# A change to a kernel

A Trainium2 kernel in raw Bass for eight cores. Each change is traced through the code before it is run; then its result is given, and at the end why.

## The inputs

From the reference program:

~~~python
D_MODEL = 1024
BATCH = 16
SEQ = 2048
DEPTH = 1
MLA_HEADS = 8
MLA_Q_RANK = 384
MLA_KV_RANK = 256
MLA_NOPE = 64
MLA_ROPE = 32
MLA_V = 64
MLA_WIDTH = MLA_HEADS * MLA_V
ROPE_THETA = 10000.0
Q_BLOCK = 128
GLA_HEADS = 4
GLA_HEAD_K = 64
GLA_HEAD_V = 128
GLA_DK = GLA_HEADS * GLA_HEAD_K
GLA_DV = GLA_HEADS * GLA_HEAD_V
GLA_GATE_RANK = 16
GLA_GATE_NORMALIZER = 16.0
GLA_CHUNK = 64
PLE_DIM = 256
EPS = 1e-6
IN_SPLITS = (
    MLA_Q_RANK,
    MLA_KV_RANK,
    MLA_ROPE,
    MLA_WIDTH,
    GLA_DK,
    GLA_DK,
    GLA_DV,
    GLA_GATE_RANK,
    GLA_DV,
    D_MODEL,
    D_MODEL,
)
IN_WIDTH = sum(IN_SPLITS)
def setup_inputs(seed: int = 0) -> dict:
    key = jax.random.key(seed)
    ks = jax.random.split(key, 24)
    f32 = jnp.float32
    def w(k, shape, fan_in):
        return jax.random.normal(k, shape, f32) * (fan_in ** -0.5)
    def gain(k, shape):
        return 1.0 + 0.02 * jax.random.normal(k, shape, f32)
    x = jax.random.normal(ks[0], (BATCH, SEQ, D_MODEL), f32)
    p = jax.random.normal(ks[1], (DEPTH, BATCH, SEQ, PLE_DIM), f32)
    offs = jax.random.randint(ks[2], (BATCH, 1), 0, 4096, dtype=jnp.int32)
    positions = offs + jnp.arange(SEQ, dtype=jnp.int32)[None, :]
    return {
        'x': x,
        'p': p,
        'positions': positions,
        'norm_in_g': gain(ks[3], (DEPTH, D_MODEL)),
        'w_in': w(ks[4], (DEPTH, D_MODEL, IN_WIDTH), D_MODEL),
        'q_norm_g': gain(ks[5], (DEPTH, MLA_Q_RANK)),
        'w_uq': w(ks[6], (DEPTH, MLA_Q_RANK, MLA_HEADS * (MLA_NOPE + MLA_ROPE)), MLA_Q_RANK),
        'kv_norm_g': gain(ks[7], (DEPTH, MLA_KV_RANK)),
        'w_ukv': w(ks[8], (DEPTH, MLA_KV_RANK, MLA_HEADS * (MLA_NOPE + MLA_V)), MLA_KV_RANK),
        'w_gk_up': w(ks[9], (DEPTH, GLA_GATE_RANK, GLA_DK), GLA_GATE_RANK),
        'b_gk': 0.1 * jax.random.normal(ks[10], (DEPTH, GLA_DK), f32),
        'gla_norm_g': gain(ks[11], (DEPTH, GLA_HEAD_V)),
        'w_mla_br': w(ks[12], (DEPTH, MLA_WIDTH, D_MODEL), MLA_WIDTH),
        'w_gla_br': w(ks[13], (DEPTH, GLA_DV, D_MODEL), GLA_DV),
        'w_out': w(ks[14], (DEPTH, D_MODEL, D_MODEL), D_MODEL),
        'w_ple': w(ks[15], (DEPTH, PLE_DIM, D_MODEL), PLE_DIM),
        'ple_norm_g': gain(ks[16], (DEPTH, D_MODEL)),
        'ple_gate_norm_g': gain(ks[17], (DEPTH, D_MODEL)),
        'w_ple_gate': w(ks[18], (DEPTH, D_MODEL, D_MODEL), D_MODEL),
        'final_norm_g': gain(ks[19], (D_MODEL,)),
    }
~~~

## The kernel

This version passes the check below. Parts that the changes do not touch are left out, as marked.

~~~python
import contextlib
import numpy as np
import concourse.bass as bass
import concourse.mybir as mybir
from concourse.bass_utils import run_bass_kernel_spmd
F32 = mybir.dt.float32
BF16 = mybir.dt.bfloat16
I32 = mybir.dt.int32
AF = mybir.ActivationFunctionType
ALU = mybir.AluOpType
NCORES = 8
SEQ = 2048
D = 1024
# ... lines 14 to 19 left out
    def mark(self, *key, by=1):
        self.total += by
        self.values[key] = self.total
        return self.sem, by
    def at(self, *key):
        return self.sem, self.known[key] if self.known is not None else 1
def _program(known):
# ... lines 27 to 30 left out
    pin = din("p", [2 * SEQ, 256])
# ... lines 32 to 54 left out
    def signal(name):
        if name not in signals:
            sem = top.enter_context(nc.semaphore("s_" + name))
            signals[name] = Signal(sem, None if known is None else known[0][name])
        return signals[name]
# ... lines 60 to 64 left out
    with top:
# ... lines 66 to 71 left out
        ident = sb(top, "ident", [128, 128], BF16)
# ... lines 73 to 75 left out
        big = top.enter_context(nc.psum_tensor("ps", [128, 8, 512], F32))
        ps = [big[:, b, :] for b in range(8)]
        tpv = ps[0].bitcast(BF16)
        kchunks = lambda w: w.rearrange("(c p) n -> p c n", p=128)
        wi = kchunks(w_in)
        SCALE = float(96 ** -0.5)
        cst_in, gc_in = signal("cst_in"), signal("gc_in")
        const_ready = signal("const_ready")
        with nc.Block() as block:
# ... lines 85 to 91 left out
            def _(dve):
                dve.wait_ge(*cst_in.at(0))
                dve.tensor_copy(out=ident[:], in_=cst[:, C_ID:C_ID + 128]).then_inc(*const_ready.mark("ident"))
                for h in range(4):
                    dve.tensor_copy(out=tri[:, h, :], in_=cst[:, C_TRI:C_TRI + 128]).then_inc(*const_ready.mark("tri", h))
                dve.wait_ge(*const_ready.at("ident"))
                dve.tensor_scalar(out=never, in0=cst[:, C_TRI:C_TRI + 128], scalar1=-1.0, scalar2=1e9,
                                  op0=ALU.add, op1=ALU.mult).then_inc(*const_ready.mark("never"))
# ... lines 100 to 111 left out
        def pass_M(wreg, g_early):
# ... lines 113 to 153 left out
            with contextlib.ExitStack() as st_:
# ... lines 155 to 163 left out
                late = h_first[:].rearrange("p c n -> p (c n)").bitcast(F32)
                xt = [sb(st_, "xt%d" % i, [128, D], F32) for i in range(2)] + [late[:, 0:D], late[:, D:2 * D]]
# ... lines 166 to 182 left out
                st = sb(st_, "stM", [128, 12], F32)
                powc = sb(st_, "powcM", [128, 2], F32)
                w_at = {n: signal("M_in_" + n) for n in ("wMa", "wMb", "wkr", "wuq", "wkk", "wkv", "gin")}
                x_in = [signal("M_x_in%d" % i) for i in range(4)]
# ... lines 187 to 193 left out
                turned, hT_full = signal("M_turned"), signal("M_hT_full")
# ... lines 195 to 222 left out
                def tensor(pe):
                    rot = [0]
                    free = {b: [] for b in range(8)}
                    def hold(b, *until):
                        for sem, v in free[b]:
                            pe.wait_ge(sem, v)
                        free[b] = list(until)
# ... lines 230 to 243 left out
                    def unit(b, u):
                        kind, c = u
                        if kind == "T":
# ... lines 247 to 249 left out
                            for k in range(8):
                                ins = pe.transpose(out=tp[:, k * 128:(k + 1) * 128], in_=hn[c][:, k * 128:(k + 1) * 128], identity=ident[:])
                                if k == 7:
                                    ins.then_inc(*turned.mark(b, c))
# ... lines 254 to 355 left out
                def sync(sp):
                    def load(b, t):
                        if b:
                            sp.wait_ge(*normed.at(b - 1, t))
                        tok = 512 * b + 128 * t
                        sp.dma_start(out=xt[t][:, :], in_=x[tok:tok + 128, :]).then_inc(*x_in[t].mark(b, t, by=16))
# ... lines 362 to 402 left out
                def gpsimd(pool):
                    def norm(b, t):
# ... lines 405 to 407 left out
                        pool.tensor_tensor(out=st[:, 4 + t:5 + t], in0=st[:, t:t + 1], in1=powc[:, 0:1], op=ALU.add).then_inc(*ms_eps.mark(b, t))
                        pool.wait_ge(*ms_eps.at(b, t))
                        pool.tensor_tensor(out=st[:, 8 + t:9 + t], in0=st[:, 4 + t:5 + t], in1=powc[:, 1:2], op=ALU.pow).then_inc(*rstd.mark(b, t))
                    def after(b, u):
                        if next_tile(b, u) is not None and b + 1 < 8:
                            norm(b + 1, next_tile(b, u))
                        elif u == ("R", 0):
# ... lines 415 to 419 left out
                            pool.tensor_tensor(out=kr[32:48, :], in0=low[32:48, 2, :], in1=low[32:48, 3, :], op=ALU.add).then_inc(*kr_rot.mark(b, 1))
                            pool.wait_ge(*kr_rot.at(b, 1))
                        elif u == ("X", 1):
# ... lines 423 to 426 left out
                            pool.tensor_tensor(out=qr[:, 1, :], in0=low[:, 2, :], in1=low[:, 3, :], op=ALU.add).then_inc(*q_rot.mark(b, 1))
                    def pair_end(b, i):
                        pool.wait_ge(*den_rc.at(b, i))
                        pool.tensor_tensor(out=dn[:], in0=dn[:], in1=sg[b % 2][:, (1 + i) % 4, :], op=ALU.mult).then_inc(*den_sg.mark(b, i))
# ... lines 431 to 434 left out
                        pool.tensor_tensor(out=ua[:, i, :], in0=oc[:], in1=dn[:], op=ALU.mult).then_inc(*ua_done.mark(b, i))
# ... lines 436 to 466 left out
                def scalar(act):
                    def stats(b, t):
                        act.wait_ge(*x_in[t].at(b, t))
                        if b:
                            act.wait_ge(*turned.at(b - 1, t))
                            act.wait_ge(*rstd.at(b - 1, t))
                        act.activation(out=hn[t][:], in_=xt[t][:, :], func=AF.Square, scale=1.0 / 32,
                                       accum_out=st[:, t:t + 1]).then_inc(*sumsq.mark(b, t))
                    def angles(b):
# ... lines 476 to 478 left out
                        act.activation(out=cs[:], in_=cs[:], func=AF.Sin, scale=TWO_PI).then_inc(*trig.mark(b))
                    def after(b, u):
# ... lines 481 to 483 left out
                        if kind in ("L", "K"):
# ... lines 485 to 490 left out
                            act.activation(out=sq[:, n, :], in_=low[:, n, :], func=AF.Square).then_inc(*low_sq.mark(b, *u))
                        elif kind == "S":
# ... lines 493 to 497 left out
                            act.activation(out=rq[:], in_=ps[bank[b, u]][:], func=AF.Ln, scale=1.0 / (256 if c else 384), bias=EPS).then_inc(*low_ln.mark(b, c))
                            act.wait_ge(*low_ln.at(b, c))
                            act.activation(out=rq[:], in_=rq[:], func=AF.Exp, scale=-0.5).then_inc(*low_rs.mark(b, c))
# ... lines 501 to 509 left out
                    def pair_end(b, i):
# ... lines 511 to 516 left out
                        act.activation(out=dn[:], in_=dn[:], func=AF.Exp, scale=-1.0).then_inc(*den_rc.mark(b, i))
                    def weights(f):
# ... lines 519 to 523 left out
                        act.activation(out=pT[f % 3][:, :, c0:512], in_=big[:, score_bank(f):score_bank(f) + 2, c0:512], func=AF.Exp,
                                       scale=SCALE).then_inc(*prob.mark(f))
# ... lines 526 to 541 left out
                def vector(dve):
                    def norm(b, t):
# ... lines 544 to 546 left out
                        dve.scalar_tensor_tensor(out=hn[t][:], in0=xt[t][:, :], scalar=st[:, 8 + t:9 + t], in1=gin_bc[:],
                                                 op0=ALU.mult, op1=ALU.mult).then_inc(*normed.mark(b, t))
                    def angles(b):
# ... lines 550 to 553 left out
                        dve.tensor_scalar(out=rev, in0=posi[:], scalar1=freq, scalar2=None, op0=ALU.mult).then_inc(*ang.mark(b, 0))
                        whole = low[:, 1:3, :].bitcast(I32)
                        dve.tensor_scalar(out=whole[:, 0, :], in0=posi[:], scalar1=freq, scalar2=0.25, op0=ALU.mult, op1=ALU.add).then_inc(*ang.mark(b, 1))
                        dve.tensor_scalar(out=whole[:, 1, :], in0=posi[:], scalar1=freq, scalar2=None, op0=ALU.mult).then_inc(*ang.mark(b, 2))
                        dve.wait_ge(*ang.at(b, 1))
                        dve.scalar_tensor_tensor(out=cs[:, 0, :], in0=rev, scalar=0.25, in1=whole[:, 0, :], op0=ALU.add, op1=ALU.subtract).then_inc(*ang.mark(b, 3))
# ... lines 560 to 562 left out
                    def after(b, u):
                        kind, c = u
                        if kind == "T":
                            tp = ps[bank[b, u]].bitcast(BF16)
                            dve.wait_ge(*turned.at(b, c))
# ... lines 568 to 580 left out
                        elif kind == "S":
                            dve.wait_ge(*low_rs.at(b, c))
                            for k in range(2 if c else 3):
                                v = ("K" if c else "L", k)
                                dve.wait_ge(*low_sq.at(b, *v))
                                dve.scalar_tensor_tensor(out=(ckvn if c else cqn)[:, k, :], in0=low[:, low_slot(v), :],
                                                         scalar=gc[:, 3 * c + k:3 * c + k + 1], in1=rq[:],
                                                         op0=ALU.mult, op1=ALU.mult).then_inc(*low_n.mark(b, c, k))
                        elif kind == "R":
# ... lines 590 to 592 left out
                            dve.tensor_tensor(out=low[0:16, 0, :], in0=p1, in1=cs[0:16, 0, :], op=ALU.mult).then_inc(*kr_mul.mark(b, 0))
                            dve.tensor_tensor(out=low[32:48, 3, :], in0=p1, in1=cs[0:16, 1, :], op=ALU.mult).then_inc(*kr_mul.mark(b, 1))
                            dve.tensor_tensor(out=low[0:16, 1, :], in0=p2, in1=cs[32:48, 1, :], op=ALU.mult).then_inc(*kr_mul.mark(b, 2))
                            dve.tensor_tensor(out=low[32:48, 2, :], in0=p2, in1=cs[32:48, 0, :], op=ALU.mult).then_inc(*kr_mul.mark(b, 3))
# ... lines 597 to 599 left out
                        elif kind == "X":
                            dve.wait_ge(*kr_rot.at(b, 1))
                            for r, n in enumerate((2, 1) if c else (0, 3)):
                                dve.tensor_tensor(out=low[:, n, :], in0=ps[bank[b, u]][:], in1=cs[:, r, :], op=ALU.mult).then_inc(*q_mul.mark(b, 2 * c + r))
                        elif kind == "V":
# ... lines 605 to 637 left out
        def pass_G(wreg, pre, hu_first, g_early):
            wP, wo, wpg, wml, wgl_, wpl = pre
# ... lines 640 to 644 left out
            with contextlib.ExitStack() as st_:
                wG = wreg[:, 0:12288].rearrange("p (c n) -> p c n", c=8)
# ... lines 647 to 664 left out
                st = [sb(st_, "stG%d" % i, [128, 3, 4], F32) for i in range(2)]
                powg = sb(st_, "powg", [128, 2, 4], F32)
                w_at = {n: signal("G_in_" + n) for n in ("wP", "wo", "wpg", "wml", "wgl_", "wpl")}
# ... lines 668 to 689 left out
                def half(h):
# ... lines 691 to 695 left out
                def tensor(pe):
                    rot = [0]
                    free = {b: [] for b in range(8)}
                    def hold(b, *until):
                        for sem, v in free[b]:
                            pe.wait_ge(sem, v)
                        free[b] = list(until)
                    def take(name, *until):
                        b = rot[0] % 3
                        rot[0] += 1
                        hold(b, *until)
# ... lines 707 to 729 left out
                    def scores(n):
# ... lines 731 to 735 left out
                        hold(3, a_out.at(n))
                        hold(4, a_out.at(n))
                        for h in range(4):
                            ins = pe.matmul(ps[3 + h % 2][:, half(h)], lhsT=kt[u % 2][lanes(h), h // 2, cols], rhs=qt[u % 2][lanes(h), h // 2, cols],
                                            start=True, stop=True)
                        ins.then_inc(*a_ps.mark(n))
                    def turn_k(n):
                        u, t = n // 4, n % 4
                        tp = ps[take(("k", n), k_tok.at(n))].bitcast(BF16)
                        for p in range(2):
                            ins = pe.transpose(out=tp[:, 128 * p:128 * p + 128], in_=kt[u % 2][:, p, 128 * t:128 * t + 128], identity=ident[:])
                        ins.then_inc(*k_turn.mark(n))
                    def outputs(n):
# ... lines 749 to 756 left out
                        hold(5, o_n.at(n))
                        hold(6, o_n.at(n))
                        for h in range(4):
                            pe.matmul(ps[5 + h % 2][:, half(h)], lhsT=AT[n % 2][:, place(h), :], rhs=vs[u % 2][:, t, 128 * h:128 * h + 128], start=True, stop=False)
                            ins = pe.matmul(ps[5 + h % 2][:, half(h)], lhsT=qt[u % 2][lanes(h), h // 2, cols], rhs=Sb[u % 2][lanes(h), h // 2, :],
                                            start=False, stop=True)
                        ins.then_inc(*o_ps.mark(n))
                    def states(n):
                        u, t = n // 4, n % 4
                        pe.wait_ge(*k_tok.at(n))
                        hold(7, s_new.at(n))
                        for h in range(4):
                            ins = pe.matmul(ps[7][lanes(h), half(h)], lhsT=ktok[n % 2][:, 64 * h:64 * h + 64],
                                            rhs=vs[u % 2][:, t, 128 * h:128 * h + 128], start=True, stop=True)
                        ins.then_inc(*s_ps.mark(n))
                    def turn_o(n):
# ... lines 773 to 775 left out
                        for h in range(4):
                            ins = pe.transpose(out=tp[:, 128 * h:128 * h + 128], in_=on[n % 2][:, place(h), :], identity=ident[:])
# ... lines 778 to 801 left out
                def sync(sp):
                    def load(u):
                        b = ORDER[u]
                        if u >= 2:
                            sp.wait_ge(*proj_ps.at(u - 2, "G", 3))
                        sp.dma_start(out=gkl[u % 2][0:16, :], in_=gl[b]).then_inc(*l_in[u % 2].mark(u, by=16))
                        sp.dma_start(out=hTs[u % 2][:], in_=hu[b, :, 0:8, :]).then_inc(*h_in[u % 2].mark(u, by=16))
# ... lines 809 to 813 left out
                    load(1)
                    for u in range(8):
                        if u + 2 < 8:
                            load(u + 2)
                        store(u)
                        if u == 1:
                            sp.wait_ge(*u_out[0].at(0))
                            sp.dma_start(out=hu_first[:], in_=hu[0]).then_inc(*hu0_in.mark(0, by=16))
                def gpsimd(pool):
# ... lines 823 to 828 left out
                    pool.dma_start(out=wpl[:], in_=kchunks(w_ple)).then_inc(*w_at["wpl"].mark(0, by=16))
# ... lines 830 to 833 left out
                    for n in range(32):
# ... lines 835 to 838 left out
                        pool.tensor_tensor(out=st[c][:, 1, :], in0=st[c][:, 0, :], in1=powg[:, 0, :], op=ALU.add).then_inc(*o_eps.mark(n))
                        pool.wait_ge(*o_eps.at(n))
                        pool.tensor_tensor(out=st[c][:, 2, :], in0=st[c][:, 1, :], in1=powg[:, 1, :], op=ALU.pow).then_inc(*o_rs.mark(n))
                def scalar(act):
                    def after(u, w):
                        kind, c = w
                        if kind == "LG":
                            if u:
                                act.wait_ge(*summed.at(u - 1, 1))
                            for p in range(2):
                                act.wait_ge(*proj_ps.at(u, "LG", p))
                                act.activation(out=soft[:, p, :], in_=ps[bank[u, "LG", p]][:], func=AF.Exp, scale=-1.0).then_inc(*e_neg.mark(u, p))
                            act.wait_ge(*e_neg.at(u, 1))
                            act.activation(out=soft[:], in_=soft[:], func=AF.Ln, bias=1.0).then_inc(*softened.mark(u))
                        elif kind == "V" and c < 3:
# ... lines 854 to 857 left out
                            if c == 2:
# ... lines 859 to 862 left out
                                act.activation(out=eb[:], in_=cum[:], func=AF.Exp, scale=-1.0 / 16).then_inc(*shrunk.mark(u))
                                act.activation(out=enb[:], in_=cum[:], func=AF.Exp, scale=1.0 / 16).then_inc(*grown.mark(u))
                        elif kind == "V":
# ... lines 866 to 869 left out
                        elif kind == "G":
# ... lines 871 to 874 left out
                    def square(n):
# ... lines 876 to 878 left out
                        act.activation(out=osq[:].rearrange("p (a h) d -> p a h d", a=2),
                                       in_=big[:, 5:7, 0:256].rearrange("p a (h d) -> p a h d", h=2), func=AF.Square, scale=float(128 ** -0.5)).then_inc(*o_sq.mark(n))
                    def state(n):
                        u, t = n // 4, n % 4
                        act.wait_ge(*s_new.at(n))
                        for p in range(2):
                            ins = act.activation(out=Sb[u % 2][:, p, :], in_=Tf[u % 2][:, p, :], func=AF.Copy, scale=el[u % 2][:, p, t + 1:t + 2])
# ... lines 886 to 900 left out
                def vector(dve):
                    def after(u, w):
                        kind, c = w
                        if kind == "V" and c == 0:
                            for p in range(2):
# ... lines 906 to 908 left out
                                dve.tensor_tensor_scan(out=cum[:, p, :], data0=Lgate[:], data1=soft[:, p, :], initial=0.0,
                                                       op0=ALU.mult, op1=ALU.add).then_inc(*summed.mark(u, p))
                        elif kind == "Q":
# ... lines 912 to 915 left out
                            dve.scalar_tensor_tensor(out=qt[u % 2][:, c, :], in0=ps[bank[u, w]][:], scalar=0.125, in1=eb[:, c, :],
                                                     op0=ALU.mult, op1=ALU.mult).then_inc(*q_out.mark(u, c))
# ... lines 918 to 926 left out
                        elif kind == "K":
# ... lines 928 to 931 left out
                            dve.tensor_tensor(out=kt[u % 2][:, c, :], in0=ps[bank[u, w]][:], in1=enb[:, c, :], op=ALU.mult).then_inc(*k_out.mark(u, c))
                    def mask(n):
# ... lines 934 to 936 left out
                        dve.tensor_tensor(out=AT[n % 2][:].rearrange("p (a h) t -> p a h t", a=2),
                                          in0=big[:, 3:5, 0:256].rearrange("p a (h t) -> p a h t", h=2),
                                          in1=tri[:].rearrange("p (a h) t -> p a h t", a=2), op=ALU.mult).then_inc(*a_out.mark(n))
# ... lines 940 to 944 left out
                    def state(n):
# ... lines 946 to 955 left out
                        for p in range(2):
                            ins = dve.scalar_tensor_tensor(out=Tf[u % 2][:, p, :], in0=Tf[u % 2][:, p, :], scalar=el[u % 2][:, p, t:t + 1],
                                                           in1=ps[7][:, 128 * p:128 * p + 128], op0=ALU.mult, op1=ALU.add)
                        ins.then_inc(*s_new.mark(n))
                    def total(n):
# ... lines 961 to 963 left out
                        dve.tensor_reduce(out=st[n % 2][:, 0, :], in_=osq[:], axis=mybir.AxisListType.X, op=ALU.add).then_inc(*o_sum.mark(n))
                    def norm(n):
# ... lines 966 to 968 left out
                        dve.tensor_tensor(out=on[n % 2][:].rearrange("p (a h) d -> p a h d", a=2),
                                          in0=big[:, 5:7, 0:256].rearrange("p a (h d) -> p a h d", h=2),
                                          in1=st[n % 2][:, 2, :].rearrange("p (a h) -> p a h", a=2).unsqueeze(3).broadcast_to([128, 2, 2, 128]), op=ALU.mult).then_inc(*o_n.mark(n))
                    def finish(n):
# ... lines 973 to 976 left out
                        dve.scalar_tensor_tensor(out=sgg[u % 2][:, :, cols], in0=ps[bank["o", n]].bitcast(BF16)[:, 0:512].rearrange("p (h t) -> p h t", h=4),
                                                 scalar=gc[:, 5:6], in1=sgg[u % 2][:, :, cols], op0=ALU.mult, op1=ALU.mult).then_inc(*ub_done.mark(n))
# ... lines 979 to 1013 left out
        def pass_P(wreg, pre, hu_first, h_first):
            wP, wo, wpg, wml, wgl_, wpl = pre
            with contextlib.ExitStack() as st_:
                gpg_bc = sb(st_, "gpg_bc", [128, D], F32)
                gple_bc = sb(st_, "gple_bc", [128, D], F32)
# ... lines 1019 to 1024 stand in the diff
                tt = [[sb(st_, "t%d%d" % (w, i), [128, 512], BF16) for i in range(2)] for w in range(2)]
                junk = sb(st_, "junkP", [128, D], BF16)
                x1n = [sb(st_, "x1n%d" % i, [128, D], BF16) for i in range(2)]
                x1nT = [sb(st_, "x1nT%d" % i, [128, 8, 128], BF16) for i in range(2)]
                pbf = [sb(st_, "pbf%d" % i, [128, 256], BF16) for i in range(2)]
                pT_ = [sb(st_, "pTP%d" % i, [128, 2, 128], BF16) for i in range(2)]
                sig = [sb(st_, "sig%d" % i, [128, D], F32) for i in range(2)]
                et = [sb(st_, "et%d" % i, [128, D], F32) for i in range(2)]
                st = sb(st_, "stP", [128, 16], F32)
                powc = sb(st_, "powc", [128, 2], F32)
                g_at = {n: signal("P_in_" + n) for n in ("gpg", "gple", "gfin")}
                hu_in = [signal("P_hu_in%d" % i) for i in range(2)]
                x_in = [signal("P_x_in%d" % i) for i in range(NX)]
                p_in = [signal("P_p_in%d" % i) for i in range(2)]
                o_out = [signal("P_o_out%d" % i) for i in range(NX)]
                mrg_ps, y_ps, gated, prod, merged = signal("P_mrg_ps"), signal("P_y_ps"), signal("P_gated"), signal("P_prod"), signal("P_merged")
                out_ps, x1_done = signal("P_out_ps"), signal("P_x1_done")
                x1_sq, x1_rs, x1_n = signal("P_x1_sq"), signal("P_x1_rs"), signal("P_x1_n")
                p_turn, pT_full, e_ps = signal("P_p_turn"), signal("P_pT_full"), signal("P_e_ps")
                e_sq, e_rs, e_n = signal("P_e_sq"), signal("P_e_rs"), signal("P_e_n")
                x1_turn, x1T_full, pg_ps = signal("P_x1_turn"), signal("P_x1T_full"), signal("P_pg_ps")
                pg_sig, e_gate, x2_done = signal("P_pg_sig"), signal("P_e_gate"), signal("P_x2_done")
                x2_sq, x2_rs, o_done = signal("P_x2_sq"), signal("P_x2_rs"), signal("P_o_done")
                powc_set, ms_eps = signal("P_powc_set"), signal("P_ms_eps")
                bank = {}
                NT = 32
# ... lines 1051 to 1056 stand in the diff
                    return 4 if n < TAIL else 2
                def r_bank(n):
                    return 6 if n == TAIL + 1 else 4
                def pg_bank(n):
                    return 4 if n == TAIL + 2 else 6
                def tensor(pe):
                    rot = [0]
                    free = {b: [] for b in range(8)}
                    def hold(b, *until):
                        for sem, v in free[b]:
                            pe.wait_ge(sem, v)
                        free[b] = list(until)
                    def take(name, *until):
                        b = 1 + rot[0] % 3
                        rot[0] += 1
                        hold(b, *until)
                        bank[name] = b
                        return b
                    def merge(g, m):
# ... lines 1076 to 1079 left out
                        for w, wy in enumerate((wml, wgl_)):
# ... lines 1081 to 1083 left out
                                                start=k == 0, stop=k == 7)
                            ins.then_inc(*mrg_ps.mark(g, m, w))
                            b = take(("y", g, m, w), prod.at(g, m, w))
                            for c in range(4):
                                ins = pe.matmul(ps[b][:], lhsT=wy[:, c, ms], rhs=hu_[:, 8 + 4 * w + c, :], start=c == 0, stop=c == 3)
# ... lines 1089 to 1097 stand in the diff
                        cs = slice(t * 128, (t + 1) * 128)
                        b = r_bank(n)
                        hold(b, x1_done.at(n))
                        hold(b + 1, x1_done.at(n))
                        if t == 0:
                            pe.wait_ge(*merged.at(g, 7))
                        for half in range(2):
                            for m in range(8):
                                ins = pe.matmul(ps[b + half][:], lhsT=mgs[g % 2][:, m, cs], rhs=wo[:, m, half * 512:(half + 1) * 512],
                                                start=m == 0, stop=m == 7)
                        ins.then_inc(*out_ps.mark(n))
                    def turn_x1(n):
                        pe.wait_ge(*x1_n.at(n))
                        hold(0, x1T_full.at(n))
                        for c in range(8):
                            ins = pe.transpose(out=tpv[:, c * 128:(c + 1) * 128], in_=x1n[n % 2][:, c * 128:(c + 1) * 128], identity=ident[:])
                        ins.then_inc(*x1_turn.mark(n))
                    def embed(n):
                        b = e_bank(n)
                        pe.wait_ge(*pT_full.at(n))
# ... lines 1118 to 1124 stand in the diff
                        pe.wait_ge(*x1T_full.at(n))
                        for half in range(2):
                            hold(pg_bank(n) + half, pg_sig.at(n))
                            for c in range(8):
                                ins = pe.matmul(ps[pg_bank(n) + half][:], lhsT=x1nT[n % 2][:, c, :], rhs=wpg[:, c, half * 512:(half + 1) * 512],
# ... lines 1130 to 1134 left out
                    for n in range(NT - 4):
                        g, t = n // 4, n % 4
                        turn_p(n)
                        residual(n)
                        merge(g + 1, 2 * t)
                        turn_x1(n)
# ... lines 1141 to 1162 stand in the diff
                        sp.dma_start(out=hus[g % 2][:, :, :], in_=hu[g]).then_inc(*hu_in[g % 2].mark(g, by=16))
                    last(sp, "G_ub_done", "G_u_out0", "G_u_out1")
                    load_hu(1)
                    for n, dst, src in (("gpg", gpg_bc, g_pg), ("gple", gple_bc, g_ple), ("gfin", gfin_bc, g_fin)):
                        sp.dma_start(out=dst[:], in_=src.partition_broadcast(128)).then_inc(*g_at[n].mark(0, by=16))
                    for n in range(2):
                        load(n)
                    for n in range(NT):
                        if n + 2 < NT:
                            load(n + 2)
# ... lines 1173 to 1185 stand in the diff
                            pool.wait_ge(*out_ps.at(4 * (g - 2) + 3))
                        pool.tensor_tensor(out=mgs[g % 2][:, m, :], in0=tt[0][m % 2][:], in1=tt[1][m % 2][:], op=ALU.add).then_inc(*merged.mark(g, m))
                    def x1_rsqrt(n):
                        pool.wait_ge(*x1_sq.at(n))
                        if n >= 2:
                            pool.wait_ge(*pg_sig.at(n - 2))
                        if n:
                            pool.wait_ge(*x1_rs.at(n - 1))
                        pool.tensor_tensor(out=st[:, 2:3], in0=st[:, 0:1], in1=powc[:, 0:1], op=ALU.add).then_inc(*ms_eps.mark(0, n))
                        pool.wait_ge(*ms_eps.at(0, n))
                        pool.tensor_tensor(out=x1_root(n), in0=st[:, 2:3], in1=powc[:, 1:2], op=ALU.pow).then_inc(*x1_rs.mark(n))
                    def rsqrt(col, squared, used, done, n):
                        pool.wait_ge(*squared.at(n))
                        if n:
                            pool.wait_ge(*used.at(n - 1))
                            pool.wait_ge(*done.at(n - 1))
                        pool.tensor_tensor(out=st[:, col + 2:col + 3], in0=st[:, col:col + 1], in1=powc[:, 0:1], op=ALU.add).then_inc(*ms_eps.mark(col, n))
                        pool.wait_ge(*ms_eps.at(col, n))
                        pool.tensor_tensor(out=st[:, col + 1:col + 2], in0=st[:, col + 2:col + 3], in1=powc[:, 1:2], op=ALU.pow).then_inc(*done.mark(n))
                    last(pool, "G_ub_done", "G_u_out0", "G_u_out1")
                    load_p(0)
                    load_p(1)
# ... lines 1208 to 1212 left out
                    for n in range(TAIL):
                        g, t = n // 4, n % 4
                        if n:
                            rsqrt(8, x2_sq, o_done, x2_rs, n - 1)
                        x1_rsqrt(n)
# ... lines 1218 to 1236 stand in the diff
                    def own_junk(sig_, *key):
                        for sem, v in last_junk:
                            act.wait_ge(sem, v)
                        last_junk[:] = [sig_.at(*key)]
# ... lines 1241 to 1245 left out
                                act.wait_ge(*prod.at(*prev, w))
                            act.activation(out=sa[w][m % 2][:], in_=ps[bank["mrg", g, m, w]][:], func=AF.Sigmoid).then_inc(*gated.mark(g, m, w))
                    def x1_stats(n):
                        act.wait_ge(*x1_done.at(n))
# ... lines 1250 to 1256 stand in the diff
                        if n:
                            act.wait_ge(*e_rs.at(n - 1))
                        act.activation(out=junk[:], in_=bank_pair(e_bank(n)), func=AF.Square, scale=1.0 / 32, accum_out=st[:, 4:5]).then_inc(*e_sq.mark(n))
                    def turn_x1(n):
                        act.wait_ge(*x1_turn.at(n))
                        if n >= 2:
                            act.wait_ge(*pg_ps.at(n - 2))
                        act.copy(out=x1nT[n % 2][:], in_=tpv.rearrange("p (c t) -> p c t", c=8)).then_inc(*x1T_full.mark(n))
                    def ple_gate(n):
# ... lines 1266 to 1268 left out
                        act.wait_ge(*x1_rs.at(n))
                        act.activation(out=sig[n % 2][:], in_=bank_pair(pg_bank(n)), func=AF.Sigmoid, scale=x1_root(n)).then_inc(*pg_sig.mark(n))
                    def x2_stats(n):
                        act.wait_ge(*x2_done.at(n))
# ... lines 1273 to 1279 stand in the diff
                    for n in range(TAIL):
                        g, t = n // 4, n % 4
                        if n:
                            ple_gate(n - 1)
# ... lines 1284 to 1286 left out
                        turn_x1(n)
                        e_stats(n)
                        gates(g + 1, 2 * t + 1)
                    ple_gate(TAIL - 1)
                    x2_stats(TAIL - 1)
# ... lines 1292 to 1299 stand in the diff
                            x1_stats(n + 2)
                        ple_gate(n)
                    x2_stats(NT - 1)
                    drain(act, "P")
                def vector(dve):
                    def products(g, m):
                        for w in range(2):
                            dve.wait_ge(*y_ps.at(g, m, w))
                            dve.wait_ge(*gated.at(g, m, w))
                            prev = (g, m - 2) if m >= 2 else (g - 1, m + 6)
                            if prev[0] >= 0:
                                dve.wait_ge(*merged.at(*prev))
                            dve.tensor_tensor(out=tt[w][m % 2][:], in0=ps[bank["y", g, m, w]][:], in1=sa[w][m % 2][:],
# ... lines 1313 to 1332 stand in the diff
                        elif n >= 2:
                            dve.wait_ge(*x2_done.at(n - 2))
                        dve.wait_ge(*e_rs.at(n))
                        dve.scalar_tensor_tensor(out=et[n % 2][:], in0=bank_pair(e_bank(n)), scalar=st[:, 5:6], in1=gple_bc[:],
                                                 op0=ALU.mult, op1=ALU.mult).then_inc(*e_n.mark(n))
                    def gate_embed(n):
                        dve.wait_ge(*pg_sig.at(n))
                        dve.wait_ge(*e_n.at(n))
                        dve.tensor_tensor(out=et[n % 2][:], in0=et[n % 2][:], in1=sig[n % 2][:], op=ALU.mult).then_inc(*e_gate.mark(n))
# ... lines 1342 to 1353 stand in the diff
                        products(0, m)
                    for n in range(NT - 4):
                        g, t = n // 4, n % 4
                        evac_p(n)
                        if n:
                            gate_embed(n - 1)
                        residual(n)
                        x1_norm(n)
                        if n:
                            final(n - 1)
                        products(g + 1, 2 * t)
                        embed(n)
                        products(g + 1, 2 * t + 1)
                    evac_p(TAIL)
# ... lines 1368 to 1385 stand in the diff
                return tensor, sync, gpsimd, scalar, vector
        with contextlib.ExitStack() as wr_:
            wreg = sb(wr_, "wreg", [128, 14208], BF16)
            g_early = (sb(wr_, "wg17", [32, 256], BF16), sb(wr_, "gkl0", [32, 512], BF16), sb(wr_, "hTG0", [128, 8, 512], BF16))
            mla = pass_M(wreg, g_early)
            with contextlib.ExitStack() as wp_:
                pre = tuple(sb(wp_, n, sh, BF16) for n, sh in (
                    ("wP", [128, 8, 2048]), ("wo", [128, 8, D]), ("wpg", [128, 8, D]), ("wml", [128, 4, D]), ("wglb", [128, 4, D]), ("wpl", [128, 2, D])))
                hu_first = sb(wp_, "hu0", [128, 16, 512], BF16)
                gla = pass_G(wreg, pre, hu_first, g_early)
                out_ = pass_P(wreg, pre, hu_first, g_early[2])
# ... lines 1397 to 1475 left out
~~~

## The check

Each version is built for the chip and then run in the instruction-level simulator with its race detector on. The run must end, and the outputs must be finite and agree with the reference within bounds. A version can fail by a data race, a semaphore race, a deadlock, NaN or inf, wrong values, a read of memory that it has not written, or a refusal by the build. The simulator fills memory that was never written with NaN and refuses most reads of bytes that still belong to an earlier tile.

## Change 1, to the kernel above

~~~diff
--- before.py
+++ after.py
@@ -1019,6 +1019,9 @@
                 gfin_bc = sb(st_, "gfin_bc", [128, D], F32)
                 NX = 4
                 xt = [sb(st_, "xtP%d" % i, [128, D], F32) for i in range(NX)]
+                xt_last = [hu_first[:, 4 * i:4 * i + 4, :].rearrange("p c n -> p (c n)").bitcast(F32) for i in range(NX)]
+                p_last = [wreg[:, 12288 + 256 * i:12544 + 256 * i] for i in range(2)]
+                pT_last = [wreg[:, 12800 + 256 * i:13056 + 256 * i].rearrange("p (c n) -> p c n", c=2) for i in range(2)]
                 hus = [hu_first, wreg[:, 0:8192].rearrange("p (c n) -> p c n", c=16)]
                 mgs = [wreg[:, 8192:12288].rearrange("p (c n) -> p c n", c=8), h_first]
                 sa = [[sb(st_, "sa%d%d" % (w, i), [128, 512], BF16) for i in range(2)] for w in range(2)]
@@ -1051,6 +1054,16 @@
                 def bank_pair(b):
                     return big[:, b:b + 2, :].rearrange("p a n -> p (a n)")
                 TAIL = NT - 4
+                def x_tile(n):
+                    return xt[n % NX][:] if n < TAIL else xt_last[n - TAIL]
+                def p_tile(n):
+                    return pbf[n % 2][:] if n < NT - 2 else p_last[n - NT + 2]
+                def p_turned(n):
+                    return pT_[n % 2][:] if n < NT - 2 else pT_last[n - NT + 2]
+                def p_bank(n):
+                    return 0 if n < TAIL else 1
+                def turned(n):
+                    return ps[p_bank(n)].bitcast(BF16)
                 def x1_root(n):
                     return st[:, 12 + n % 2:13 + n % 2]
                 def e_bank(n):
@@ -1089,9 +1102,9 @@
                             ins.then_inc(*y_ps.mark(g, m, w))
                     def turn_p(n):
                         pe.wait_ge(*p_in[n % 2].at(n))
-                        hold(0, pT_full.at(n))
+                        hold(p_bank(n), pT_full.at(n))
                         for c in range(2):
-                            ins = pe.transpose(out=tpv[:, c * 128:(c + 1) * 128], in_=pbf[n % 2][:, c * 128:(c + 1) * 128], identity=ident[:])
+                            ins = pe.transpose(out=turned(n)[:, c * 128:(c + 1) * 128], in_=p_tile(n)[:, c * 128:(c + 1) * 128], identity=ident[:])
                         ins.then_inc(*p_turn.mark(n))
                     def residual(n):
                         g, t = n // 4, n % 4
@@ -1118,7 +1131,7 @@
                         for half in range(2):
                             hold(b + half, e_sq.at(n), e_n.at(n))
                             for c in range(2):
-                                ins = pe.matmul(ps[b + half][:], lhsT=pT_[n % 2][:, c, :], rhs=wpl[:, c, half * 512:(half + 1) * 512],
+                                ins = pe.matmul(ps[b + half][:], lhsT=p_turned(n)[:, c, :], rhs=wpl[:, c, half * 512:(half + 1) * 512],
                                                 start=c == 0, stop=c == 1)
                         ins.then_inc(*e_ps.mark(n))
                     def ple_gate(n):
@@ -1141,22 +1154,26 @@
                         embed(n)
                         merge(g + 1, 2 * t + 1)
                         ple_gate(n)
-                    for n in (TAIL, TAIL + 1):
-                        turn_p(n)
-                        residual(n)
+                    turn_p(TAIL)
+                    residual(TAIL)
+                    turn_p(TAIL + 1)
+                    residual(TAIL + 1)
+                    turn_p(TAIL + 2)
+                    turn_p(TAIL + 3)
                     for n in range(TAIL, NT):
                         embed(n)
                         turn_x1(n)
                         if n + 2 < NT:
-                            turn_p(n + 2)
                             residual(n + 2)
                         ple_gate(n)
                     drain(pe, "P")
                 def sync(sp):
                     def load(n):
-                        if n >= NX:
+                        if n == TAIL:
+                            sp.wait_ge(*y_ps.at(6, 7, 1))
+                        elif NX <= n < TAIL:
                             sp.wait_ge(*o_out[n % NX].at(n - NX))
-                        sp.dma_start(out=xt[n % NX][:], in_=x[128 * n:128 * n + 128, :]).then_inc(*x_in[n % NX].mark(n, by=16))
+                        sp.dma_start(out=x_tile(n), in_=x[128 * n:128 * n + 128, :]).then_inc(*x_in[n % NX].mark(n, by=16))
                     def load_hu(g):
                         if g >= 2:
                             sp.wait_ge(*y_ps.at(g - 2, 7, 1))
@@ -1173,13 +1190,13 @@
                         if n % 4 == 0 and n // 4 + 2 < 8:
                             load_hu(n // 4 + 2)
                         sp.wait_ge(*o_done.at(n))
-                        sp.dma_start(out=out[128 * n:128 * n + 128, :], in_=xt[n % NX][:]).then_inc(*o_out[n % NX].mark(n, by=16))
+                        sp.dma_start(out=out[128 * n:128 * n + 128, :], in_=x_tile(n)).then_inc(*o_out[n % NX].mark(n, by=16))
                     drain(sp, "P")
                 def gpsimd(pool):
                     def load_p(n):
-                        if n >= 2:
+                        if 2 <= n < NT - 2:
                             pool.wait_ge(*p_turn.at(n - 2))
-                        pool.dma_start(out=pbf[n % 2][:], in_=pin[128 * n:128 * n + 128, :]).then_inc(*p_in[n % 2].mark(n, by=16))
+                        pool.dma_start(out=p_tile(n), in_=pin[128 * n:128 * n + 128, :]).then_inc(*p_in[n % 2].mark(n, by=16))
                     def join(g, m):
                         pool.wait_ge(*prod.at(g, m, 1))
                         if g >= 2 and m == 0:
@@ -1218,19 +1235,22 @@
                         join(g + 1, 2 * t)
                         rsqrt(4, e_sq, e_n, e_rs, n)
                         load_p(n + 2)
+                        if n >= TAIL - 2:
+                            load_p(n + 4)
                         join(g + 1, 2 * t + 1)
                     rsqrt(8, x2_sq, o_done, x2_rs, TAIL - 1)
                     x1_rsqrt(TAIL)
-                    load_p(TAIL + 2)
-                    for n in range(TAIL, NT):
-                        if n + 1 < NT:
-                            x1_rsqrt(n + 1)
-                        rsqrt(4, e_sq, e_n, e_rs, n)
-                        if n > TAIL:
-                            rsqrt(8, x2_sq, o_done, x2_rs, n - 1)
-                        elif n == TAIL:
-                            load_p(TAIL + 3)
-                    rsqrt(8, x2_sq, o_done, x2_rs, NT - 1)
+                    x1_rsqrt(TAIL + 1)
+                    rsqrt(4, e_sq, e_n, e_rs, TAIL)
+                    x1_rsqrt(TAIL + 2)
+                    rsqrt(4, e_sq, e_n, e_rs, TAIL + 1)
+                    rsqrt(8, x2_sq, o_done, x2_rs, TAIL)
+                    x1_rsqrt(TAIL + 3)
+                    rsqrt(4, e_sq, e_n, e_rs, TAIL + 2)
+                    rsqrt(8, x2_sq, o_done, x2_rs, TAIL + 1)
+                    rsqrt(4, e_sq, e_n, e_rs, TAIL + 3)
+                    rsqrt(8, x2_sq, o_done, x2_rs, TAIL + 2)
+                    rsqrt(8, x2_sq, o_done, x2_rs, TAIL + 3)
                     drain(pool, "P")
                 def scalar(act):
                     last_junk = []
@@ -1250,7 +1270,7 @@
                         own_junk(x1_sq, n)
                         if n:
                             act.wait_ge(*x1_rs.at(n - 1))
-                        act.activation(out=junk[:], in_=xt[n % NX][:], func=AF.Square, scale=1.0 / 32, accum_out=st[:, 0:1]).then_inc(*x1_sq.mark(n))
+                        act.activation(out=junk[:], in_=x_tile(n), func=AF.Square, scale=1.0 / 32, accum_out=st[:, 0:1]).then_inc(*x1_sq.mark(n))
                     def e_stats(n):
                         act.wait_ge(*e_ps.at(n))
                         own_junk(e_sq, n)
@@ -1273,7 +1293,7 @@
                         own_junk(x2_sq, n)
                         if n:
                             act.wait_ge(*x2_rs.at(n - 1))
-                        act.activation(out=junk[:], in_=xt[n % NX][:], func=AF.Square, scale=1.0 / 32, accum_out=st[:, 8:9]).then_inc(*x2_sq.mark(n))
+                        act.activation(out=junk[:], in_=x_tile(n), func=AF.Square, scale=1.0 / 32, accum_out=st[:, 8:9]).then_inc(*x2_sq.mark(n))
                     last(act, "G_ub_done", "G_u_out0", "G_u_out1")
                     for m in range(8):
                         gates(0, m)
@@ -1292,8 +1312,8 @@
                     x1_stats(TAIL)
                     x1_stats(TAIL + 1)
                     for n in range(TAIL, NT):
+                        turn_x1(n)
                         e_stats(n)
-                        turn_x1(n)
                         if n > TAIL:
                             x2_stats(n - 1)
                         if n + 2 < NT:
@@ -1313,20 +1333,20 @@
                                               op=ALU.mult).then_inc(*prod.mark(g, m, w))
                     def evac_p(n):
                         dve.wait_ge(*p_turn.at(n))
-                        if n >= 2:
+                        if 2 <= n < NT - 2:
                             dve.wait_ge(*e_ps.at(n - 2))
-                        dve.tensor_copy(out=pT_[n % 2][:], in_=tpv[:, 0:256].rearrange("p (c t) -> p c t", c=2)).then_inc(*pT_full.mark(n))
+                        dve.tensor_copy(out=p_turned(n), in_=turned(n)[:, 0:256].rearrange("p (c t) -> p c t", c=2)).then_inc(*pT_full.mark(n))
                     def residual(n):
                         dve.wait_ge(*out_ps.at(n))
                         dve.wait_ge(*x_in[n % NX].at(n))
-                        dve.tensor_tensor(out=xt[n % NX][:], in0=xt[n % NX][:], in1=bank_pair(r_bank(n)), op=ALU.add).then_inc(*x1_done.mark(n))
+                        dve.tensor_tensor(out=x_tile(n), in0=x_tile(n), in1=bank_pair(r_bank(n)), op=ALU.add).then_inc(*x1_done.mark(n))
                     def x1_norm(n):
                         if n == 0:
                             dve.wait_ge(*g_at["gpg"].at(0))
                         elif n >= 2:
                             dve.wait_ge(*x1_turn.at(n - 2))
                         dve.wait_ge(*x1_done.at(n))
-                        dve.tensor_tensor(out=x1n[n % 2][:], in0=xt[n % NX][:], in1=gpg_bc[:], op=ALU.mult).then_inc(*x1_n.mark(n))
+                        dve.tensor_tensor(out=x1n[n % 2][:], in0=x_tile(n), in1=gpg_bc[:], op=ALU.mult).then_inc(*x1_n.mark(n))
                     def embed(n):
                         if n == 0:
                             dve.wait_ge(*g_at["gple"].at(0))
@@ -1342,12 +1362,12 @@
                         dve.wait_ge(*e_gate.at(n))
                         dve.wait_ge(*x1_n.at(n))
                         dve.wait_ge(*x1_sq.at(n))
-                        dve.tensor_tensor(out=xt[n % NX][:], in0=xt[n % NX][:], in1=et[n % 2][:], op=ALU.add).then_inc(*x2_done.mark(n))
+                        dve.tensor_tensor(out=x_tile(n), in0=x_tile(n), in1=et[n % 2][:], op=ALU.add).then_inc(*x2_done.mark(n))
                     def final(n):
                         if n == 0:
                             dve.wait_ge(*g_at["gfin"].at(0))
                         dve.wait_ge(*x2_rs.at(n))
-                        dve.scalar_tensor_tensor(out=xt[n % NX][:], in0=xt[n % NX][:], scalar=st[:, 9:10], in1=gfin_bc[:],
+                        dve.scalar_tensor_tensor(out=x_tile(n), in0=x_tile(n), scalar=st[:, 9:10], in1=gfin_bc[:],
                                                  op0=ALU.mult, op1=ALU.mult).then_inc(*o_done.mark(n))
                     last(dve, "G_ub_done", "G_u_out0", "G_u_out1")
                     for m in range(8):
@@ -1368,18 +1388,19 @@
                     gate_embed(TAIL - 1)
                     residual(TAIL)
                     x1_norm(TAIL)
-                    final(TAIL - 1)
                     evac_p(TAIL + 1)
                     residual(TAIL + 1)
                     x1_norm(TAIL + 1)
+                    evac_p(TAIL + 2)
+                    evac_p(TAIL + 3)
+                    final(TAIL - 1)
                     for n in range(TAIL, NT):
                         embed(n)
+                        if n + 2 < NT:
+                            residual(n + 2)
+                            x1_norm(n + 2)
                         if n > TAIL:
                             final(n - 1)
-                        if n + 2 < NT:
-                            evac_p(n + 2)
-                            residual(n + 2)
-                            x1_norm(n + 2)
                         gate_embed(n)
                     final(NT - 1)
                     drain(dve, "P")
~~~

### Trace

1. The hunks in order:
 - New views: `xt_last` (four F32 tiles over `hu_first`), `p_last` and `pT_last` (`wreg` columns 12288 to 13312).
 - Helpers `x_tile`, `p_tile`, `p_turned`, `p_bank` and `turned`. With NT=32 and TAIL=28, the x switch is at n=28 and the p switch at n=30.
 - PE: `turn_p` uses bank 1 for n>=28, `embed` reads `p_turned`, and the tail issues turn_p(28..31) early.
 - SP: `load(28)` waits `y_ps(6,7,1)`, and loads 29..31 have no wait of their own.
 - Pool: `load_p` loses its wait for n>=30, `load_p(n + 4)` is added at n=26 and 27, and the tail is unrolled.
 - ACT: `turn_x1` goes before `e_stats` in the tail.
 - DVE: tail order changes, and `evac_p` loses its wait for n>=30.

2. Shapes of the views. `hu_first` is [128,16,512] BF16. Four chunks are 2048 BF16, which bitcast to 1024 F32, equal to `xt`. `p_last` is 256 wide and `pT_last` is 2x128, ending at column 13312 of 14208. `hus[1]` covers 0:8192 and `mgs[0]` covers 8192:12288, so no overlap follows in pass P. The views cost no new space.

3. Are the bytes of `hu_first` dead when load(28) writes them? `hus[0]` holds even groups, the last being 6. PE runs `merge(g + 1, ...)` for g=5 at n=20..23, so `y_ps(6,7,1)` marks the last matmul of group 6, and matmuls complete in order. The SP wait covers this. Loads 29..31 follow on the same sequencer after that wait has passed. Closed.

4. Could `x_in` mix increments? `x_in[0]` carries 24 and then 28. load(28) is issued in SP trip n=26, after trip 25 waited for `o_done(25)`. DVE ran residual(24), which waited for x_in 24, before that. Increment 24 is therefore complete and waited on before 28 starts. The same holds for 29..31. On `o_out`, the out DMA of 28 may overlap that of 24, but no printed wait after load(27) uses an intermediate value; load(27) waits at 23 before out 27 is issued. `drain` is left out. No fault shown there.

5. Bank 1 for the p transposes. Banks 1..3 are the rotating ones of `take`, whose free lists carry `gated` or `prod` waits. `hold(p_bank(n), pT_full.at(n))` honours the last holder of bank 1, and then turn_p(29) waits pT_full(28), and so on. `e_bank` in the tail is 2 and 3, so bank 1 stays apart. In `turned(n)` the view is a BF16 bitcast of one bank, with PE transposing BF16 at unit step. Legal and ordered.

6. Cycle check on the tail.
 - PE reaches turn_p(30) and turn_p(31) after residual(29). DVE's evac_p(30) and evac_p(31) come after x1_norm(29), which needs only out_ps(29) and x1_turn(27).
 - residual(29) on banks 6 and 7 needs pg_sig(27), which ACT issues from `ple_gate(TAIL - 1)` before the tail.
 - Pool runs x1_rsqrt(28), x1_rsqrt(29), then the e rsqrt(28). ACT gives x1_stats(28), x1_stats(29), turn_x1(28), e_stats(28) in that order, and PE gives embed(28) and turn_x1(28).
 - x1_rsqrt(30) needs pg_sig(28). ACT does x1_stats(30) and then ple_gate(28), and x1_stats(30) needs residual(30) on DVE, which precedes gate_embed(28).
 - final(28) follows residual(31). PE reaches residual(31) after turn_x1(29), with bank 4 freed by x1_done(30).
 - Pool's rsqrt8(28) needs x2_sq(28) and o_done(27), both produced earlier.
 No cycle appears.

7. The p loads, by hand. `p_in = [signal("P_p_in%d" % i) for i in range(2)]`, and each `load_p(n)` does `.then_inc(*p_in[n % 2].mark(n, by=16))`. Loads 0, 2, ..., 26 bring `p_in[0]` to 14*16 = 224. Load 28 makes 240 and load 30 makes 256. In the old code, load 30 waited `p_turn(28)`. That transpose itself followed PE's wait for 240, so only one DMA per semaphore was ever in flight.

8. Now Pool trip n=26 (TAIL-2) runs `load_p(n + 2)`, so load 28, which waits p_turn(26) and issues. Directly after it, `load_p(n + 4)` is load 30, where `2 <= n < NT - 2` is 2 <= 30 < 30, false, so no wait. Nothing stands between the two. Could PE already have passed the wait for 240? `turn_p(28)` does `pe.wait_ge(*p_in[n % 2].at(n))`, which cannot pass before load 28 lands, while Pool issues load 30 immediately. Two DMAs are therefore in flight on `p_in[0]`, with a waiter at the middle value 240.

9. Does one issuing queue order them? The Trainium skill, in its page on DMA bandwidth and descriptors, says each DMA's +16 is a count from up to 16 independent engines, that completion is not FIFO per issuing engine, and that two in-flight DMAs sharing a semaphore let the wait pass on the later one's increments. So 240 can be reached by part of load 28 plus part of load 30, while `pbf[0]` for tile 28 is incomplete. The transpose could then read stale data from tile 26.

10. Trip n=27 repeats it on `p_in[1]`: load 29 (240) and load 31 (256) back to back, with turn_p(29) waiting for 240. The waits at 256 for tiles 30 and 31 are sound, since 256 is the full total.

11. Remaining places. `p_last` for 30 and 31 is first written after Pool's `last(...)` on pass G, and `pT_last` after DVE's own. Any pass G use of `wreg` above 12288 is in left-out lines and bears on no verdict here. evac_p(28) and evac_p(29) keep the e_ps(26) and e_ps(27) waits. The removed evac wait is covered by the separate `pT_last` buffers.

12. Weighing. The space, ordering and cycle questions close on printed lines. The one that does not is the shared `p_in` semaphore in trips 26 and 27, present by program order on every schedule. It should be reported as a wait that different increments can meet; a stale read or data race on `pbf` would be its consequence. The forecast is a semaphore race. The residual doubt is whether the simulator orders DMAs of one Pool queue.

Verdict before the run: it fails with a semaphore race (chance of passing: 12 in 100).

### Result

The version failed with a semaphore race.

~~~text
SemaphoreRace: PE (I-9890) waits for semaphore $208 s_P_p_in0 >= 240, which can be met by Pool (I-11975) (incremented it to 240) and also by Pool (I-11976) (incremented it to 256): on hardware the wait may pass after either.
~~~

## Trying a fix

Step 8 found it: PE's wait for `s_P_p_in0 >= 240` is `turn_p(28)`; Pool I-11975 is load 28, I-11976 load 30, adding up to 256. Load 30 must be ordered after load 28 lands; `p_in[1]` likewise. A Pool wait inside `load_p` mends both without new semaphores.

~~~diff
--- before.py
+++ after.py
@@ -1197,4 +1197,6 @@
                         if 2 <= n < NT - 2:
                             pool.wait_ge(*p_turn.at(n - 2))
+                        elif n >= NT - 2:
+                            pool.wait_ge(*p_in[n % 2].at(n - 2))
                         pool.dma_start(out=p_tile(n), in_=pin[128 * n:128 * n + 128, :]).then_inc(*p_in[n % 2].mark(n, by=16))
                     def join(g, m):
~~~

Loads 30 and 31 are issued only after Pool has seen 240 on their semaphore, so their increments follow those that PE's wait counts. Loads 28 and 29 depend only on `p_turn(26)` and `p_turn(27)`, which PE reaches without this Pool work, so no cycle arises. The early loads, private buffers and tail order stay. A hidden fault in the `wreg` views, the `hu_first` tiles or the left-out drains remains the main risk. Chance of passing: 87 in 100.

The patched version deadlocked.

~~~text
DeadlockException: Deadlock detected!
simulate(): machine quiescent with 5 timeline(s) still parked — deadlock:
  Core 0: DVE waits for SP, SP waits for DVE.
  Core 0: DVE is stuck at I-18172 (EventSemaphore, just before kernel.py:1344): s_P_x_in3 (Sem207) is 112 and must be >= 128. SP I-10608 (DMACopy, kernel.py:1176) would add 16, but comes 2 instructions after I-10606, where SP is stuck.
  Core 0: SP is stuck at I-10606 (EventSemaphore, just before kernel.py:1193): s_P_o_done (Sem238) is 28 and must be >= 29. DVE I-18178 (TensorScalarPtr, kernel.py:1372) would add 1, but comes 6 instructions after I-18172, where DVE is stuck; 3 more instructions would add to it.
[cut]
~~~

### A second try, on top of the first

The semaphore race is gone; the run now shows a deadlock that it hid. DVE's wait for `s_P_x_in3 >= 128` is `residual(31)`, since loads 3 to 27 give 112. SP would issue load 31 in trip 29, after `store` of trip 28, which waits for `o_done` 29, tile 28's. DVE adds that in `final(28)`, which the change moved behind `residual(n + 2)` and so, in trip 29, behind `residual(31)`. Step 6 left SP out of its cycle check. The printed message is cut after these two engines. The repair must issue load 31 before SP waits for `o_done(28)`. Its tile `xt_last[3]` is its own, so that is open, and the new DVE order can stay. Loads 28 to 30 already precede the waits they could block.

~~~diff
--- before.py
+++ after.py
@@ -1186,6 +1186,8 @@
                         load(n)
                     for n in range(NT):
-                        if n + 2 < NT:
+                        if n + 2 < NT - 1:
                             load(n + 2)
+                        if n == TAIL:
+                            load(NT - 1)
                         if n % 4 == 0 and n // 4 + 2 < 8:
                             load_hu(n // 4 + 2)
~~~

Trip 28 issues loads 30 and 31 before waiting for `o_done(28)`, so `residual(31)` and then `final(28)` can run. SP has by then seen `o_done(27)`, which follows DVE's wait for 112 on `x_in[3]`, so no middle count is shared, and each load still happens once. The remaining trips of PE, ACT, Pool and DVE show no cycle on printed lines. Left-out waits and the drains, with tile 24 to 31 stores in flight, remain a risk. Chance of passing: 88 in 100.

The patched version passed the check.

The run confirms that neither the race nor the deadlock remains in the simulator; the patched version was not run on a chip. Issuing load 31 in trip 28 takes nothing of the change away. The Pool wait gives up the overlap of loads 28 and 30, and of 29 and 31, and holds back the join behind it. No other printed place needs mending. The Pool wait is all that separates the run with the race from the deadlocked one, and the move of load 31 all that separates the deadlocked run from the passing one; the second patch was not run without the first. Two sentences of the tries ask for too much. Load 30 need not follow the landing of load 28 if it has a separate semaphore, and the deadlock could also be mended by putting `final(28)` back before `residual(31)` on DVE.

## Why change 1 failed

The first rule comes from the message and from the Trainium skill's DMA page: two DMAs in flight on one semaphore let a wait for the earlier total pass on part of each. A chip could therefore transpose `pbf[0]` while tile 28 is incomplete (not run). Before the change load 30 waited `p_turn(28)`, which follows PE's own wait for load 28. The added Pool wait puts load 30 after load 28 has landed: an increment that a wait does not count is safe when it is ordered after that wait, as before the change, or after the increments that the wait counted, as now.

The second fault follows another rule: an engine that issues in program order must reach a DMA without first waiting for something that depends on it. SP issues a load two trips ahead, but each trip ends in the wait of the store. Formerly DVE ran final(28) before residual(31), so SP got past that wait and issued load 31 in time. The change reversed the two on DVE and left SP's order alone.

The trace in hindsight. The forecast of a semaphore race was right. Steps 8 and 9 decided it: back-to-back loads, a waiter at the middle total, and completion that is not FIFO. The result settles the doubt of step 12: one Pool queue does not order the two increments. Step 10's second pair, on `p_in[1]`, is not in the message; the patched version orders it by the same Pool wait. Step 6 is false where it says that no cycle appears, and so is step 12 where it counts the cycle question closed: the first try uncovered the deadlock between DVE and SP. Step 6 is also false where it says that `x1_norm(29)` needs only out_ps(29) and x1_turn(27): it waits for `x1_done(29)`, and so for `x_in[1].at(29)`, which comes from SP. Step 8 is also false in its clause that turn_p(28) cannot pass before load 28 lands; step 9 says the opposite, rightly. Step 11 rested on left-out lines for `wreg` above 12288, and step 4 left `drain` unseen; the passing run reported nothing against either.

To carry over. When a change drops the wait before a DMA because its destination is now a fresh buffer, check whether that wait also kept the DMA's semaphore to one transfer in flight; if a waiter stands at the earlier total, give the second transfer a separate semaphore, or issue it only after that waiter has passed or after the first transfer has landed. When it reorders one engine's tail, follow the cycle check through the engine that issues the loads as well.
